# A change to a kernel

A Trainium2 kernel in Tile. Each change is traced through the code before it is run; then its result is given, and at the end why.

## The inputs

From the reference program:

~~~python
D_MODEL = 1024
BATCH = 1
SEQ = 256
DEPTH = 2
HEAD_DIM = 64
N_DIFF_HEADS = 4
DIFF_V_DIM = 2 * HEAD_DIM
DIFF_QK = N_DIFF_HEADS * 2 * HEAD_DIM
DIFF_WIDTH = N_DIFF_HEADS * DIFF_V_DIM
N_FOX_HEADS = 8
FOX_WIDTH = N_FOX_HEADS * HEAD_DIM
N_BUCKETS = 32
MAX_DISTANCE = 128
Q_BLOCK = 128
N_KEYS = 128
N_EXPERTS = N_KEYS * N_KEYS
PEER_HEADS = 8
PEER_TOPK = 16
PEER_QDIM = 256
PEER_HALF = PEER_QDIM // 2
TOKEN_BLOCK = 128
EPS = 1e-6
IN_SIZES = (DIFF_QK, DIFF_QK, DIFF_WIDTH, FOX_WIDTH, FOX_WIDTH, FOX_WIDTH, N_FOX_HEADS, D_MODEL, D_MODEL)
IN_WIDTH = sum(IN_SIZES)
CTX_LEN = 256
GRID_W = 64
N_MOD = 9
D_FF = 2816
FNET_GROUPS = 4
FNET_GROUP_DIM = 128
FNET_DIM = FNET_GROUPS * FNET_GROUP_DIM
NA_HEADS = 8
NA_HEAD_DIM = 64
NA_DIM = NA_HEADS * NA_HEAD_DIM
NA_KH = 8
NA_KW = 16
AB_IN_DIM = FNET_DIM + 3 * NA_DIM
AB_OUT_DIM = FNET_DIM + NA_DIM
MLA_HEADS = 8
MLA_NOPE = 128
MLA_ROPE = 64
MLA_V = 128
MLA_Q_RANK = 384
MLA_KV_RANK = 128
ROPE_BASE = 10000.0
def setup_inputs(seed=0):
    out = dict(first_inputs(seed))
    for name, value in second_inputs(seed + 1).items():
        if name != "x":
            out[name + "_2"] = value
    return out
def setup_inputs(seed=0):
    import zlib
    import numpy as np
    out = dict(_drawn_inputs(seed))
    spreads = {}
    factors = {'b_forget': 2.676,
     'diff_subln_g': 4.432,
     'norm2_g': 6.366,
     'final_norm_g': 2.815,
     'norm_g_2': 8.0,
     'ab_rpb_2': 8.0,
     'mla_g_q_2': 8.0,
     'mla_g_kv_2': 26.296,
     'final_g_2': 7.883}
    for name, (base, spread) in spreads.items():
        noise = np.random.default_rng([zlib.crc32(name.encode()), seed]).standard_normal(out[name].shape)
        drawn = base * np.exp(spread * noise) if base else spread * noise
        out[name] = __import__('jax').numpy.asarray(drawn.astype(out[name].dtype))
    for name, factor in factors.items():
        out[name] = (out[name] * factor).astype(out[name].dtype)
    return out
~~~

## The kernel

This version passes the check below. Parts that the changes do not touch are left out, as marked.

~~~python
import math
from contextlib import ExitStack
import concourse.bass as bass
import concourse.tile as tile
from concourse import mybir
F32 = mybir.dt.float32
F32R = mybir.dt.float32r
U32 = mybir.dt.uint32
AF = mybir.ActivationFunctionType
ALU = mybir.AluOpType
AX = mybir.AxisListType
NEG = -1.0e30
EPS = 1e-6
DEPTH = 2
DFF_CH = 22
ADA = dict(gate=5, norm2=0, na=9, ffn=3, mixe=3)
AHEAD, NAT, NAT0 = 17, 15, 10
SMB, SBB, PSM = 4, 4, (2, 1, 1)
MIXSPLIT = lambda nc, i: None
class Emit:
    def __init__(self, tc, ctx, a):
        self.tc, self.nc, self.ctx, self.a = tc, tc.nc, ctx, a
        nc = self.nc
        self.const = ctx.enter_context(tc.tile_pool(name="const", bufs=1))
        self.ring = ctx.enter_context(tc.tile_pool(name="ring", bufs=1))
        self.ps = ctx.enter_context(tc.tile_pool(name="psum", bufs=4, space=bass.MemoryType.PSUM))
        self.small = ctx.enter_context(tc.tile_pool(name="small", bufs=4))
    def sec(self, n):
        pass
    def phase_psum(self, es, name, **bufs):
        self.pp = es.enter_context(self.tc.tile_pool(name="ps_" + name, bufs=1, space=bass.MemoryType.PSUM,
                                                     reuse_waits="tile"))
        self.pbufs = bufs
    def psum(self, shape, tag):
        return self.pp.tile(shape, F32, tag=tag, name=tag, bufs=self.pbufs[tag])
    def psg(self, shape):
        return self.ps.tile(shape, F32, tag="A", name="A")
    def load(self, src, n):
        raw = self.ring.tile([128, 2048], F32, tag="raw", name="raw", bufs=3)
        self.nc.sync.dma_start(raw[:, :n], src)
        return raw
    def split(self, raw, n, eng=None):
        nc = self.nc
        hi = self.ring.tile([128, 2048], F32R, tag="hi", name="hi", bufs=2)
        lo = self.ring.tile([128, 2048], F32R, tag="lo", name="lo", bufs=2)
        for o in range(0, n, 1024):
            c = slice(o, min(n, o + 1024))
            nc.scalar.activation(hi[:, c], raw[:, c], AF.Copy)
            e = eng[o // 1024] if isinstance(eng, tuple) else eng or nc.vector
            e.tensor_tensor(lo[:, c], raw[:, c], hi[:, c].bitcast(F32), op=ALU.subtract)
        return hi, lo
    def weights(self, src, n, eng=None):
        return self.split(self.load(src, n), n, eng)
    def mm3(self, out, l, r, first, last):
        nc = self.nc
        nc.tensor.matmul(out, l[0], r[0], start=first, stop=False)
        nc.tensor.matmul(out, l[0], r[1], start=False, stop=False)
        nc.tensor.matmul(out, l[1], r[0], start=False, stop=last)
    def hilo(self, hi, lo, src):
        self.nc.scalar.activation(hi, src, AF.Copy)
        self.nc.vector.tensor_tensor(lo, src, hi.bitcast(F32), op=ALU.subtract)
    def rstd(self, ss, n, d):
        nc = self.nc
        m = self.small.tile([128, n], F32, tag="rm%d" % n, name="rm")
        nc.vector.tensor_scalar(m, ss, 1.0 / d, EPS, op0=ALU.mult, op1=ALU.add)
        r = self.small.tile([128, n], F32, tag="rr%d" % n, name="rr")
        nc.gpsimd.tensor_tensor(r, m, self.mhalf[:, :n], op=ALU.pow)
        return r
    def gbcast(self, pool, src, n, tag):
        t = pool.tile([128, n], F32, tag=tag, name=tag)
        self.nc.gpsimd.dma_start(t, src.partition_broadcast(128))
        return t
    def constants(self):
        nc, a, c = self.nc, self.a, self.const
        kp = c.tile([128, 364], F32, name="kpack")
# ... lines 76 to 83 left out
        self.iota = c.tile([128, 128], F32, name="iota")
        nc.gpsimd.iota(self.iota, pattern=[[1, 128]], base=0, channel_multiplier=0,
                       allow_small_or_imprecise_dtypes=True)
        self.ones = c.tile([128, 128], F32, name="ones")
        nc.vector.memset(self.ones, 1.0)
        self.mhalf = c.tile([128, 8], F32, name="mhalf")
        nc.vector.memset(self.mhalf, -0.5)
        self.mods = [c.tile([128, 72, 2], F32, name="mods%d" % l) for l in range(DEPTH)]
    def norm_tok(self, pool, X, g, hT, raw=None):
        nc = self.nc
        xg, dg = {}, []
        for tb in range(2):
            ss = []
            for b in range(2):
                c = slice(512 * b, 512 * b + 512)
                junk = pool.tile([128, 512], F32, tag="nsqj", name="nsqj", bufs=2)
                s_ = self.small.tile([128, 1], F32, tag="ss%d" % b, name="ss")
                nc.scalar.activation(junk, X[:, tb, c], AF.Square, accum_out=s_)
                ss.append(s_)
                xg[tb, b] = pool.tile([128, 512], F32, tag="njunk", name="xg", bufs=4)
                nc.vector.tensor_tensor(xg[tb, b], X[:, tb, c], g[:, c], op=ALU.mult)
            m0 = self.small.tile([128, 1], F32, tag="nm0", name="nm0")
            nc.vector.tensor_scalar(m0, ss[0], 1.0 / 1024, EPS, op0=ALU.mult, op1=ALU.add)
            m = self.small.tile([128, 1], F32, tag="nm1", name="nm1")
            nc.vector.tensor_scalar(m, ss[1], 1.0 / 1024, m0, op0=ALU.mult, op1=ALU.add)
            r = self.small.tile([128, 1], F32, tag="nr1", name="nr1")
            nc.gpsimd.tensor_tensor(r, m, self.mhalf[:, :1], op=ALU.pow)
            d = pool.tile([128, 128], F32, tag="ndiag", name="ndiag", bufs=2)
            nc.vector.tensor_scalar(d, self.ident, r, None, op0=ALU.mult)
            dg.append(d)
        for b in range(2):
            for tb in range(2):
                p = self.psg([128, 4, 128])
                for q in range(4):
                    nc.tensor.matmul(p[:, q, :], xg[tb, b][:, 128 * q:128 * q + 128], dg[tb], start=True, stop=True)
                sl = (slice(None), slice(4 * b, 4 * b + 4), slice(128 * tb, 128 * tb + 128))
                if hT is not None:
                    self.hilo(hT[0][sl], hT[1][sl], p)
                if raw is not None:
                    nc.vector.tensor_copy(raw[sl], p)
    def ada_setup(self):
        nc, a, c = self.nc, self.a, self.const
        self.ada_todo = [(l, nb) for l in range(DEPTH) for nb in range(18)]
        self.sc = c.tile([128, 8, 32], F32, name="adasc")
        nc.vector.memset(self.sc, 0.0)
        nc.scalar.activation(self.sc[:, :, 0:2], self.cv, AF.Silu)
    def ada(self, n):
        for _ in range(min(n, len(self.ada_todo))):
            self.ada_block(*self.ada_todo.pop(0))
    def ada_block(self, l, nb):
        nc, a = self.nc, self.a
        p = self.psg([128, 512])
        for kh in range(2):
            w = self.load(a["ada_w"][l, nb, kh], 2048)
            for cidx in range(4):
                nc.tensor.matmul(p[32 * cidx:32 * cidx + 32, :], self.sc[:, 4 * kh + cidx, :],
                                 w[:, 512 * cidx:512 * cidx + 512], start=kh == 0, stop=kh == 1,
                                 tile_position=(0, 32 * cidx))
        e = self.small.tile([128, 512], F32, tag="adae", name="adae", bufs=2)
        nc.scalar.activation(e, p, AF.Copy)
        p2 = self.psg([128, 4, 2])
        for q in range(4):
            nc.tensor.matmul(p2[:, q, :], e[:, 128 * q:128 * q + 128], self.adasel, start=True, stop=True)
        nc.vector.tensor_tensor(self.mods[l][:, 4 * nb:4 * nb + 4, :], p2,
                                self.adab[:, l, 4 * nb:4 * nb + 4].unsqueeze(2).to_broadcast([128, 4, 2]),
                                op=ALU.add)
    def softmax_rows(self, pool, ps, mask, nk, tag):
        nc = self.nc
        sb = pool.tile([128, 256], F32, tag=tag, name="sb", bufs=SBB)
        mx = pool.tile([128, 1], F32, tag="mx", name="mx", bufs=SMB)
        nc.vector.tensor_tensor_reduce(sb[:, :nk], ps, mask, 1.0, -3.0e38, ALU.add, ALU.max, mx)
        nm = pool.tile([128, 1], F32, tag="nm", name="nm", bufs=SMB)
        nc.vector.tensor_scalar(nm, mx, -1.0, None, op0=ALU.mult)
        s = pool.tile([128, 1], F32, tag="sm", name="sm", bufs=SMB)
        nc.scalar.activation(sb[:, :nk], sb[:, :nk], AF.Exp, bias=nm, accum_out=s)
        r = pool.tile([128, 1], F32, tag="sr", name="sr", bufs=SMB)
        nc.vector.reciprocal(r, s)
        return sb, r
    def mixer1(self, l, X):
        nc, a, tc = self.nc, self.a, self.tc
        lam_init = 0.8 - 0.6 * math.exp(-0.3 * l)
        with ExitStack() as es:
            P = es.enter_context(tc.tile_pool(name="mix%d" % l, bufs=1, reuse_waits="tile"))
            self.phase_psum(es, "mix%d" % l, S=PSM[0], T=PSM[1], Y=PSM[2])
            row = P.tile([128, 1424], F32, name="row")
            (nc.sync if l == 0 else nc.gpsimd).dma_start(row, a["mixrow"][l].partition_broadcast(128))
            g1, lam, subg, bfb = row[:, 0:1024], row[:, 1024:1280], row[:, 1280:1408], row[:, 1408:1424]
            pack = P.tile([128, 2560], F32, name="pack")
            nc.gpsimd.dma_start(pack, a["mixpack"][l])
            biasd = pack[:, 0:1536].rearrange("p (h k) -> p h k", h=4)
            maskf = pack[:, 1536:1920]
            tri = pack[:, 1920:2432].rearrange("p (b k) -> p b k", b=2)
            wffr = pack[:, 2432:2560].rearrange("p (k n) -> p k n", k=8)
            hT = (P.tile([128, 8, 256], F32R, name="hTh"), P.tile([128, 8, 256], F32R, name="hTl"))
            self.sec("m1norm")
            self.norm_tok(P, X, g1, hT)
            lp = P.tile([128, 2, 64], F32, name="lp")
            lv = lam.rearrange("p (a b d) -> p a b d", a=2, b=2)
            nc.vector.tensor_tensor(lp, lv[:, :, 0, :], lv[:, :, 1, :], op=ALU.mult)
            ls2 = P.tile([128, 2], F32, name="ls2")
            nc.vector.tensor_reduce(ls2, lp, axis=AX.X, op=ALU.add)
            nc.scalar.activation(ls2, ls2, AF.Exp)
            nlam = P.tile([128, 1], F32, name="nlam")
# ... lines 187 to 189 left out
            def fm_pair(i):
                w = self.weights(a["w_in_fm"][l, i], 2048, MIXSPLIT(nc, i))
                p = self.psg([128, 2, 256])
                for c in range(2):
                    for k in range(8):
                        o = (c * 8 + k) * 128
                        self.mm3(p[:, c, :], (w[0][:, o:o + 128], w[1][:, o:o + 128]),
                                 (hT[0][:, k, :], hT[1][:, k, :]), k == 0, k == 7)
                return p
            def tm_block(i):
                ps = [self.psg([128, 512]) for _ in range(2)]
                for kh in range(2):
                    w = self.weights(a["w_in_tm"][l, 2 * i + kh], 2048, MIXSPLIT(nc, 4 * i))
                    for tb in range(2):
                        for k4 in range(4):
                            k = 4 * kh + k4
                            ts = slice(128 * tb, 128 * tb + 128)
                            ws = slice(512 * k4, 512 * k4 + 512)
                            self.mm3(ps[tb], (hT[0][:, k, ts], hT[1][:, k, ts]), (w[0][:, ws], w[1][:, ws]),
                                     k == 0, k == 7)
                return ps
            qk = {}
            for nm in ("d", "f"):
                qT = P.tile([128, 4, 256], F32, name="qT" + nm)
                kP = P.tile([128, 4, 2, 256], F32, name="kP" + nm)
                nc.gpsimd.memset(kP[64:128, :, 0, :], 0.0)
                nc.gpsimd.memset(kP[0:64, :, 1, :], 0.0)
                qk[nm] = (qT, kP)
            vtok = {nm: P.tile([128, 2, 512], F32, name="v" + nm) for nm in ("d", "f")}
            self.sec("m1misc")
            def project(gi, nm):
# ... lines 221 to 225 left out
                for i in range(2):
                    p = fm_pair(4 * gi + 2 + i)
                    nc.vector.tensor_copy(kP[0:64, 2 * i:2 * i + 2, 0, :], p[0:64])
                    nc.vector.tensor_copy(kP[64:128, 2 * i:2 * i + 2, 1, :], p[64:128])
                ps = tm_block(gi)
                for tb in range(2):
                    nc.scalar.activation(vtok[nm][:, tb, :], ps[tb], AF.Copy)
            project(0, "d")
            wffh = P.tile([128, 8, 16], F32R, name="wffh")
            wffl = P.tile([128, 8, 16], F32R, name="wffl")
            self.hilo(wffh, wffl, wffr)
            pf = self.psum([128, 2, 16], "Y")
            for tb in range(2):
                for k in range(8):
                    ts = slice(128 * tb, 128 * tb + 128)
                    self.mm3(pf[:, tb, :], (hT[0][:, k, ts], hT[1][:, k, ts]),
                             (wffh[:, k, :], wffl[:, k, :]), k == 0, k == 7)
            sh = [128, 2, 16]
            z = P.tile(sh, F32, name="fz")
            nc.vector.tensor_tensor(z, pf, bfb.unsqueeze(1).to_broadcast(sh), op=ALU.add)
            az = P.tile(sh, F32, name="faz")
            nc.vector.scalar_tensor_tensor(az, z, -1.0, z, op0=ALU.mult, op1=ALU.max)
            ez = P.tile(sh, F32, name="fez")
            nc.scalar.activation(ez, az, AF.Exp, scale=-1.0)
            u1 = P.tile(sh, F32, name="fu1")
            nc.vector.tensor_scalar(u1, ez, 1.0, None, op0=ALU.add)
            d1 = P.tile(sh, F32, name="fd1")
            nc.vector.tensor_scalar(d1, u1, -1.0, None, op0=ALU.add)
            nc.vector.tensor_tensor(d1, ez, d1, op=ALU.subtract)
            ru = P.tile(sh, F32, name="fru")
            nc.vector.reciprocal(ru, u1)
            nc.vector.tensor_tensor(d1, d1, ru, op=ALU.mult)
            lu = P.tile(sh, F32, name="flu")
            nc.scalar.activation(lu, u1, AF.Ln)
            nc.vector.tensor_tensor(lu, lu, d1, op=ALU.add)
            lsg = P.tile([128, 2, 128], F32, name="flsg")
            nc.gpsimd.memset(lsg, 0.0)
            nc.vector.scalar_tensor_tensor(lsg[:, :, 0:16], z, 0.0, lu, op0=ALU.min, op1=ALU.subtract)
            pc = self.psum([128, 256], "Y")
            for tb in range(2):
                nc.tensor.matmul(pc, lsg[:, tb, :], tri[:, tb, :], start=tb == 0, stop=tb == 1)
            cT = P.tile([128, 256], F32, name="fcT")
            nc.scalar.activation(cT, pc, AF.Copy)
            yf = (P.tile([128, 4, 256], F32R, name="yfh"), P.tile([128, 4, 256], F32R, name="yfl"))
            yd = (P.tile([128, 4, 256], F32R, name="ydh"), P.tile([128, 4, 256], F32R, name="ydl"))
            self.sec("diff")
            qT, kP = qk["d"]
            for tb in range(2):
                nk = 128 * (tb + 1)
                ts = slice(128 * tb, 128 * tb + 128)
                po = self.psum([128, 4, 128], "Y")
                for h in range(4):
                    mk = biasd[:, h, 128 * tb:128 * tb + nk] if tb else biasd[:, h, 0:128]
                    p = self.psum([128, 2, 256], "S")
                    e = []
                    for m in range(2):
# ... lines 282 to 284 left out
                    nr = P.tile([128, 1], F32, tag="nr", name="nr", bufs=SMB)
# ... lines 286 to 288 left out
                    nc.vector.scalar_tensor_tensor(w[:, :nk], w[:, :nk], e[0][1], e[1][0][:, :nk],
                                                   op0=ALU.mult, op1=ALU.add)
                    pt = self.psum([128, 2, 128], "T")
                    for kb in range(tb + 1):
                        nc.tensor.transpose(pt[:, kb, :], w[:, 128 * kb:128 * kb + 128], self.ident)
                    wT = P.tile([128, 2, 128], F32, tag="wT", name="wT", bufs=4)
# ... lines 295 to 298 left out
                o = P.tile([128, 4, 128], F32, tag="njunk", name="do", bufs=4)
                nc.scalar.activation(o, po, AF.Copy)
                sq = P.tile([128, 4, 128], F32, tag="njunk", name="dsq", bufs=4)
                nc.vector.tensor_tensor(sq, o, o, op=ALU.mult)
                ss = self.small.tile([128, 4], F32, tag="ss4", name="ss4")
# ... lines 304 to 306 left out
                nc.vector.tensor_tensor(o, o, subg.unsqueeze(1).to_broadcast([128, 4, 128]), op=ALU.mult)
                pt = self.psum([128, 4, 128], "T")
                for h in range(4):
                    nc.tensor.transpose(pt[:, h, :], o[:, h, :], self.ident)
# ... lines 311 to 314 left out
            for tb in range(2):
                nk = 128 * (tb + 1)
                ts = slice(128 * tb, 128 * tb + 128)
                mk = maskf[:, 128 * tb:128 * tb + nk] if tb else maskf[:, 0:128]
                py = self.psum([128, 4, 128], "Y")
                for h in range(8):
                    p = self.psum([128, 256], "S")
                    dl = P.tile([128, 128], F32, tag="fdl", name="fdl", bufs=3)
                    nc.vector.tensor_scalar(dl, cT[:, ts], self.fsel[:, 0:1], self.fsel[:, 2 + h:3 + h],
                                            op0=ALU.mult, op1=ALU.add)
                    dr = P.tile([128, 256], F32, tag="fdr", name="fdr", bufs=3)
# ... lines 326 to 330 left out
                    nc.vector.tensor_scalar(sb[:, :nk], sb[:, :nk], r, None, op0=ALU.mult)
                    pt = self.psum([128, 2, 128], "T")
                    for kb in range(tb + 1):
                        nc.tensor.transpose(pt[:, kb, :], sb[:, 128 * kb:128 * kb + 128], self.ident)
                    wT = P.tile([128, 2, 128], F32, tag="wT", name="wT", bufs=4)
# ... lines 336 to 342 left out
            gab = P.tile([128, 16, 256], F32, name="gab")
            for i in range(8):
                p = fm_pair(8 + i)
                nc.vector.tensor_copy(gab[:, 2 * i:2 * i + 2, :], p)
                if i >= 8 - ADA["gate"]:
                    self.ada(1)
            for i in range(4):
                nc.scalar.activation(gab[:, 4 * i:4 * i + 4, :], gab[:, 4 * i:4 * i + 4, :], AF.Sigmoid)
            self.sec("do")
            mg = (P.tile([128, 8, 256], F32R, name="hTh"), P.tile([128, 8, 256], F32R, name="hTl"))
            td = P.tile([128, 8, 256], F32, name="kPd")
            for j, (nm, y) in enumerate((("w_do", yd), ("w_fo", yf))):
                for half in range(2):
                    w = self.weights(a[nm][l, half], 2048)
                    for q in range(0, 4, 2):
                        m = 4 * half + q
                        p = self.psg([128, 2, 256])
                        for z in range(2):
                            for k in range(4):
# ... lines 362 to 366 left out
                        else:
                            t = P.tile([128, 2, 256], F32, tag="mt", name="mt", bufs=2)
# ... lines 369 to 372 left out
            for dh in range(2):
                ps = [self.psg([128, 512]) for _ in range(2)]
                for kh in range(2):
                    w = self.weights(a["w_out"][l, 2 * dh + kh], 2048)
                    for tb in range(2):
                        ts = slice(128 * tb, 128 * tb + 128)
                        for k4 in range(4):
                            k = 4 * kh + k4
                            ws = slice(512 * k4, 512 * k4 + 512)
                            self.mm3(ps[tb], (mg[0][:, k, ts], mg[1][:, k, ts]), (w[0][:, ws], w[1][:, ws]),
                                     k == 0, k == 7)
                for tb in range(2):
                    xs = X[:, tb, 512 * dh:512 * dh + 512]
                    nc.vector.tensor_tensor(xs, ps[tb], xs, op=ALU.add)
    def peer(self, l, X, native_pairs, ahead):
        nc, a, tc = self.nc, self.a, self.tc
        with ExitStack() as es:
            P = es.enter_context(tc.tile_pool(name="peer%d" % l, bufs=1, reuse_waits="tile"))
            self.phase_psum(es, "peer%d" % l, S=1, T=1, U=2)
            hT = (P.tile([128, 8, 256], F32R, name="phTh"), P.tile([128, 8, 256], F32R, name="phTl"))
            idxT = P.tile([128, 3, 256], F32, name="idxT")
            def u_pair(pi):
                raw = self.load(a["expert_u"][l, pi], 2048)
                p = self.psum([128, 2, 256], "U")
                nat = pi < native_pairs
                if not nat:
                    w = self.split(raw, 2048)
                for c in range(2):
                    for k in range(8):
                        o = (c * 8 + k) * 128
                        if nat:
                            nc.tensor.matmul(p[:, c, :], raw[:, o:o + 128], hF[:, k, :], start=k == 0, stop=k == 7)
                        else:
                            self.mm3(p[:, c, :], (w[0][:, o:o + 128], w[1][:, o:o + 128]),
                                     (hT[0][:, k, :], hT[1][:, k, :]), k == 0, k == 7)
                act = P.tile([128, 2, 256], F32, tag="act", name="act", bufs=ahead)
                nc.scalar.activation(act, p, AF.Gelu)
                return act
            acts = {}
            hF = P.tile([128, 8, 256], F32, name="phF")
            with ExitStack() as es2:
                Q = es2.enter_context(tc.tile_pool(name="topk%d" % l, bufs=1, reuse_waits="tile"))
                g2 = self.gbcast(Q, a["norm2_g"][l], 1024, "g2")
                skT = Q.tile([128, 2, 128], F32, name="skT")
                nc.gpsimd.dma_start(skT, a["sub_keysT"][l])
                self.sec("norm2")
                self.norm_tok(Q, X, g2, hT)
                self.ada(ADA["norm2"])
                self.sec("query")
                S = [Q.tile([128, 16, 128], F32, name="S%d" % tb) for tb in range(2)]
                for i in range(8):
                    w = self.weights(a["w_query"][l, i], 2048, nc.gpsimd)
                    p = self.psg([128, 2, 256])
                    for c in range(2):
                        for k in range(8):
                            o = (c * 8 + k) * 128
                            self.mm3(p[:, c, :], (w[0][:, o:o + 128], w[1][:, o:o + 128]),
                                     (hT[0][:, k, :], hT[1][:, k, :]), k == 0, k == 7)
                    qT = Q.tile([128, 2, 256], F32, tag="qT", name="qT", bufs=2)
                    nc.scalar.activation(qT, p, AF.Copy)
                    p2 = self.psum([128, 2, 2, 128], "S")
                    for tb in range(2):
                        for c in range(2):
                            nc.tensor.matmul(p2[:, tb, c, :], qT[:, c, 128 * tb:128 * tb + 128], skT[:, c, :],
                                             start=True, stop=True)
                    for tb in range(2):
                        nc.scalar.activation(S[tb][:, 2 * i:2 * i + 2, :], p2[:, tb], AF.Copy)
                for b in range(2):
                    ks = slice(4 * b, 4 * b + 4)
                    nc.gpsimd.tensor_tensor(hF[:, ks, :], hT[0][:, ks, :].bitcast(F32), hT[1][:, ks, :].bitcast(F32),
                                            op=ALU.add)
                self.sec("nat0")
                for pi in range(NAT0):
                    acts[pi] = u_pair(pi)
                if l == DEPTH - 1:
                    while self.ada_todo and self.ada_todo[0][0] == 0:
                        self.ada(1)
                self.sec("topk")
                for tb in range(2):
                    V = Q.tile([128, 8, 2, 16], F32, tag="V", name="V", bufs=2)
                    I = Q.tile([128, 8, 2, 16], U32, tag="I", name="I", bufs=2)
                    for hp in range(16):
# ... lines 455 to 458 left out
                        s2 = Q.tile([128, 128], F32, tag="s2", name="s2", bufs=3)
# ... lines 460 to 462 left out
                    If = Q.tile([128, 8, 2, 16], F32, tag="If", name="If", bufs=2)
                    nc.vector.tensor_copy(If, I)
                    C = Q.tile([128, 8, 112], F32, tag="C", name="C", bufs=2)
                    for o, x0, nx, ny in ((0, 0, 4, 16), (64, 4, 12, 4)):
                        sh = [128, 8, nx, ny]
                        nc.vector.tensor_tensor(
                            C[:, :, o:o + nx * ny].rearrange("p h (x y) -> p h x y", x=nx),
                            V[:, :, 0, x0:x0 + nx].unsqueeze(3).to_broadcast(sh),
                            V[:, :, 1, 0:ny].unsqueeze(2).to_broadcast(sh), op=ALU.add)
                    B = Q.tile([128, 8, 16], F32, tag="B", name="B", bufs=2)
                    J = Q.tile([128, 8, 16], U32, tag="J", name="J", bufs=2)
                    for h in range(8):
                        nc.vector.max(B[:, h, 0:8], C[:, h, :])
                        nc.vector.max_index(J[:, h, 0:8], B[:, h, 0:8], C[:, h, :])
                        c2 = Q.tile([128, 112], F32, tag="c2", name="c2", bufs=3)
# ... lines 478 to 480 left out
                    ge = Q.tile([128, 8, 16], F32, tag="ge", name="ge", bufs=2)
                    nc.vector.tensor_tensor(ge, B, B[:, :, 0:1].to_broadcast([128, 8, 16]), op=ALU.subtract)
                    nc.scalar.activation(ge, ge, AF.Exp)
                    gs = self.small.tile([128, 8], F32, tag="gs", name="gs")
# ... lines 485 to 487 left out
                    sel = self.lookup(Q, J, If)
                    pt = self.psum([128, 3, 128], "T")
                    for z, t in enumerate((sel[0], sel[1], ge.rearrange("p h k -> p (h k)"))):
                        nc.tensor.transpose(pt[:, z, :], t, self.ident)
                    nc.scalar.activation(idxT[:, :, 128 * tb:128 * tb + 128], pt, AF.Copy)
            gpool = es.enter_context(tc.tile_pool(name="g%d" % l, bufs=1, reuse_waits="tile"))
            with ExitStack() as es2:
                Q = es2.enter_context(tc.tile_pool(name="gb%d" % l, bufs=1, reuse_waits="tile"))
                G = {}
                for gi in range(2):
                    G[gi] = gpool.tile([128, 32, 32, 8], F32, tag="G", name="G", bufs=2)
                self.sec("gbuild")
                for t0 in range(0, 256, 8):
                    st = Q.tile([128, 2, 32, 8], F32, tag="gst", name="gst", bufs=2)
                    tag = "lo" if (t0 // 8) % 2 else "hi"
                    oh = self.ring.tile([128, 2, 8, 128], F32, tag=tag, name="oh", bufs=2)
                    for hf in range(2):
                        sh = [128, 4, 128]
                        tt = t0 + 4 * hf
                        io = self.iota.unsqueeze(1).to_broadcast(sh)
                        oj, oi = oh[:, 0, 4 * hf:4 * hf + 4, :], oh[:, 1, 4 * hf:4 * hf + 4, :]
                        nc.vector.tensor_tensor(oj, io, idxT[:, 1, tt:tt + 4].unsqueeze(2).to_broadcast(sh),
                                                op=ALU.is_equal)
                        nc.vector.tensor_tensor(oi, io, idxT[:, 0, tt:tt + 4].unsqueeze(2).to_broadcast(sh),
                                                op=ALU.is_equal)
                        ng = 3 if hf else 2
                        sh2 = [128, ng, 128]
                        nc.gpsimd.tensor_tensor(oi[:, 0:ng, :], oi[:, 0:ng, :],
                                                idxT[:, 2, tt:tt + ng].unsqueeze(2).to_broadcast(sh2), op=ALU.mult)
                        for t in range(ng, 4):
                            nc.scalar.activation(oi[:, t, :], oi[:, t, :], AF.Copy, scale=idxT[:, 2, tt + t:tt + t + 1])
                        pg = self.psg([128, 4, 128])
                        for t in range(4):
                            nc.tensor.matmul(pg[:, t, :], oj[:, t, :], oi[:, t, :], start=True, stop=True)
# ... lines 522 to 529 left out
                self.sec("nat1")
                for pi in range(NAT0, native_pairs):
                    acts[pi] = u_pair(pi)
            self.sec("u2")
            for pi in range(native_pairs, min(ahead, 64)):
                acts[pi] = u_pair(pi)
            self.sec("pmain")
            acc = [[self.psg([128, 512]) for _ in range(2)] for _ in range(2)]
            R = es.enter_context(tc.tile_pool(name="pc%d" % l, bufs=2, reuse_waits="tile"))
            for pi in range(64):
                gi, go = divmod(2 * pi, 32)
                if gi >= 2 and go == 0:
                    gt = gpool.tile([128, 32, 32, 8], F32, tag="G", name="G", bufs=2)
                    nc.sync.dma_start(gt, self.gdram[l][gi - 2])
                    G[gi] = gt
                act = acts.pop(pi)
                av = act.rearrange("p c (g t) -> p c g t", t=8)
                nc.vector.tensor_tensor(av, av, G[gi][:, :, go:go + 2, :].rearrange("p g c t -> p c g t"), op=ALU.mult)
                ch = R.tile([128, 2, 256], F32R, tag="ch", name="ch")
                cl = R.tile([128, 2, 256], F32R, tag="cl", name="cl")
                self.hilo(ch, cl, act)
                w = self.weights(a["expert_v"][l, pi], 2048)
                for c in range(2):
                    for tb in range(2):
                        ts = slice(128 * tb, 128 * tb + 128)
                        for dh in range(2):
                            ws = slice(1024 * c + 512 * dh, 1024 * c + 512 * dh + 512)
                            self.mm3(acc[tb][dh], (ch[:, c, ts], cl[:, c, ts]), (w[0][:, ws], w[1][:, ws]),
                                     pi == 0 and c == 0, pi == 63 and c == 1)
                if pi + ahead < 64:
                    acts[pi + ahead] = u_pair(pi + ahead)
            for tb in range(2):
                for dh in range(2):
                    xs = X[:, tb, 512 * dh:512 * dh + 512]
                    nc.vector.tensor_tensor(xs, acc[tb][dh], xs, op=ALU.add)
    def lookup(self, Q, J, If):
        nc = self.nc
        Jv = J.rearrange("p h k -> p (h k)")
        D = Q.tile([128, 4, 128], U32, tag="D", name="D", bufs=2)
# ... lines 569 to 572 left out
        Df = Q.tile([128, 4, 128], F32, tag="Df", name="Df", bufs=2)
        nc.vector.tensor_copy(Df, D)
        nc.vector.tensor_scalar(Df[:, 2, :], Df[:, 2, :], 4.0, None, op0=ALU.add)
        Jf = Q.tile([128, 128], F32, tag="Jf", name="Jf", bufs=2)
        nc.vector.tensor_copy(Jf, Jv)
        nc.vector.tensor_scalar(Jf, Jf, 64.0, None, op0=ALU.is_ge)
        x = Q.tile([128, 2, 128], F32, tag="xy", name="xy", bufs=2)
# ... lines 580 to 582 left out
        sel = []
        sh = [128, 8, 16, 16]
        for z in range(2):
            eq = self.ring.tile(sh, F32, tag=("hi", "lo")[z], name="eq", bufs=2)
            nc.vector.tensor_tensor(eq.rearrange("p h k r -> p (h k) r"),
                                    x[:, z, :].unsqueeze(2).to_broadcast([128, 128, 16]),
                                    self.iota[:, 0:16].unsqueeze(1).to_broadcast([128, 128, 16]), op=ALU.is_equal)
            nc.gpsimd.tensor_tensor(eq, eq, If[:, :, z, :].unsqueeze(2).to_broadcast(sh), op=ALU.mult)
            t = Q.tile([128, 128], F32, tag="sel%d" % z, name="sel", bufs=2)
            nc.vector.tensor_reduce(t, eq.rearrange("p h k r -> p (h k) r"), axis=AX.X, op=ALU.add)
            sel.append(t)
        return sel
    def norm_fm(self, pool, XT, vs, gs, sh, hT):
        nc = self.nc
        for v in vs:
            cs = slice(256 * v, 256 * v + 256)
            for k in range(8):
                sq = self.np_.tile([128, 256], F32, tag="nsq", name="nsq", bufs=4)
# ... lines 601 to 603 left out
                else:
                    nacc = self.np_.tile([128, 256], F32, tag="nsq", name="nacc", bufs=4)
# ... lines 606 to 608 left out
            for k in range(8):
                xr = self.np_.tile([128, 256], F32, tag="nxr", name="nxr", bufs=2)
                nc.vector.tensor_tensor(xr, XT[:, k, cs], rb, op=ALU.mult)
                t = self.np_.tile([128, 256], F32, tag="nt", name="nt", bufs=3)
                nc.scalar.activation(t, xr, AF.Identity, scale=gs[:, k, v:v + 1], bias=sh[:, k, v:v + 1])
                self.hilo(hT[0][:, k, cs], hT[1][:, k, cs], t)
    def rstd_bcast(self, pool, sqs, d):
        nc = self.nc
        pss = self.psum([128, 2, 2], "T")
        n = len(sqs)
        for b in range(2):
# ... lines 620 to 622 left out
        r = self.rstd(pss[:, :, 0], 2, d)
        prb = self.psum([128, 256], "Y")
        for b in range(2):
            dg = self.np_.tile([128, 128], F32, tag="ndg", name="ndg", bufs=2)
# ... lines 627 to 629 left out
    def ffn(self, l, f, XT, hT, n):
        nc, a, tc = self.nc, self.a, self.tc
        with ExitStack() as es:
            P = es.enter_context(tc.tile_pool(name="ffn%d%d" % (l, f), bufs=1, reuse_waits="tile"))
            self.phase_psum(es, "ffn%d%d" % (l, f), D=2, T=1, Y=1)
            vs = (0, 1) if n == 512 else (0,)
            md = self.mods[l]
            i0 = 6 * f
            while self.ada_todo and self.ada_todo[0][0] <= l:
                self.ada(1)
            gs, sh, gt = self.mod_cols(P, l, i0, 2 * f, 0.5)
            self.norm_fm(P, XT, vs, gs, sh, hT)
            self.ada(ADA["ffn"])
            for half in range(2):
                ah = P.tile([128, 11, n], F32R, tag="ah", name="ah")
                al = P.tile([128, 11, n], F32R, tag="al", name="al")
                for j in range(11):
                    w = self.weights(a["ffn_gu"][l, f, 11 * half + j], 2048)
                    pp = [self.psg([128, n]) for _ in range(2)]
                    for z in range(2):
                        for k in range(8):
# ... lines 651 to 653 left out
                    s = P.tile([128, n], F32, tag="fs", name="fs", bufs=2)
                    nc.scalar.activation(s, pp[0], AF.Silu)
                    t = P.tile([128, n], F32, tag="ft", name="ft", bufs=2)
                    nc.vector.tensor_tensor(t, pp[1], s, op=ALU.mult)
                    self.hilo(ah[:, j, :], al[:, j, :], t)
                for m in range(8):
                    w = self.weights(a["ffn_dn"][l, f, half, m], 11 * 128)
                    p = self.psum([128, n], "D")
                    for j in range(11):
                        self.mm3(p, (w[0][:, 128 * j:128 * j + 128], w[1][:, 128 * j:128 * j + 128]),
                                 (ah[:, j, :], al[:, j, :]), j == 0, j == 10)
                    self.residual(XT, m, p, gt, vs)
    def residual(self, XT, m, p, gt, vs):
        for v in vs:
            cs = slice(256 * v, 256 * v + 256)
            self.nc.vector.scalar_tensor_tensor(XT[:, m, cs], p[:, cs], gt[:, m, v:v + 1], XT[:, m, cs],
                                                op0=ALU.mult, op1=ALU.add)
    def mod_cols(self, P, l, i0, gi, gscale):
        nc = self.nc
        md = self.mods[l]
        sh = md[:, 8 * i0:8 * i0 + 8, :]
        gs = self.np_.tile([128, 8, 2], F32, tag="gs", name="gs", bufs=2)
        nc.vector.scalar_tensor_tensor(gs, md[:, 8 * (i0 + 1):8 * (i0 + 2), :], 1.0,
# ... lines 677 to 679 left out
        if gscale != 1.0:
            g2 = self.np_.tile([128, 8, 2], F32, tag="gt", name="gt", bufs=2)
            nc.vector.tensor_scalar(g2, gt, gscale, None, op0=ALU.mult)
            gt = g2
        return gs, sh, gt
    def fm_chunk(self, p, w, c, K, hT, n, cstride=None):
        for k in range(K):
            o = (c * K + k) * 128
            self.mm3(p, (w[0][:, o:o + 128], w[1][:, o:o + 128]), (hT[0][:, k, :n], hT[1][:, k, :n]),
                     k == 0, k == K - 1)
    def attn_probs(self, P, p, nk, scale, bias=None):
        nc = self.nc
        sb = P.tile([128, 512], F32, tag="pe", name="pe", bufs=3)
        mx = P.tile([128, 1], F32, tag="mx", name="mx", bufs=SMB)
        nm = P.tile([128, 1], F32, tag="nm", name="nm", bufs=SMB)
        s = P.tile([128, 1], F32, tag="sm", name="sm", bufs=SMB)
# ... lines 696 to 699 left out
        else:
            m0 = P.tile([128, 1], F32, tag="m0", name="m0")
# ... lines 702 to 704 left out
            s2 = P.tile([128, 1], F32, tag="sm2", name="sm2")
# ... lines 706 to 708 left out
        r = P.tile([128, 1], F32, tag="sr", name="sr", bufs=SMB)
# ... lines 710 to 712 left out
    def probs_T(self, PT, sb, nkb, qb):
        nc = self.nc
        pt = self.psum([128, 4, 128], "T")
        for kb in range(nkb):
            nc.tensor.transpose(pt[:, kb, :], sb[:, 128 * kb:128 * kb + 128], self.ident)
        nc.scalar.activation(PT[:, :nkb, 128 * qb:128 * qb + 128], pt[:, :nkb, :], AF.Copy)
    def mixer_even(self, l, XT, hT):
        nc, a, tc = self.nc, self.a, self.tc
        with ExitStack() as es:
            P = es.enter_context(tc.tile_pool(name="mixe", bufs=1, reuse_waits="tile"))
            self.phase_psum(es, "mixe", S=2, T=1, Y=1)
            gs, sh, gt = self.mod_cols(P, l, 3, 1, 1.0)
            self.norm_fm(P, XT, (0, 1), gs, sh, hT)
            self.ada(ADA["mixe"])
            dft = P.tile([128, 1280], F32, name="dft")
            nc.gpsimd.dma_start(dft, a["k_dft"])
            dftd = dft[:, 0:256]
            dftn = dft[:, 256:1280].rearrange("p (z b n) -> p z b n", z=2, b=2)
            uT = P.tile([128, 4, 512], F32, name="uT")
            qT = P.tile([128, 4, 512], F32, name="nqT")
            kP = P.tile([128, 4, 2, 512], F32, name="nkP")
            nc.gpsimd.memset(kP[64:128, :, 0, :], 0.0)
            nc.gpsimd.memset(kP[0:64, :, 1, :], 0.0)
            v = P.tile([128, 4, 512], F32, name="nv")
            for i in range(6):
                w = self.weights(a["ab_in_fm"][i], 2048)
                for c in range(2):
                    p = self.psg([128, 512])
                    self.fm_chunk(p, w, c, 8, hT, 512)
                    j = (2 * i + c) % 4
                    if i < 2:
                        nc.scalar.activation(uT[:, j, :], p, AF.Copy)
                    elif i < 4:
                        nc.scalar.activation(qT[:, j, :], p, AF.Copy, scale=0.125)
                    else:
                        nc.vector.tensor_copy(kP[0:64, j, 0, :], p[0:64])
                        nc.vector.tensor_copy(kP[64:128, j, 1, :], p[64:128])
            pv = [self.psg([128, 512]) for _ in range(4)]
            for kh in range(2):
                w = self.weights(a["ab_in_v"][kh], 2048)
                for tb in range(4):
                    ts = slice(128 * tb, 128 * tb + 128)
# ... lines 755 to 762 left out
            for g in range(4):
                rt = P.tile([128, 4, 256], F32, tag="rt", name="rt", bufs=2)
                for nb in range(4):
                    p = self.psg([128, 256])
                    nc.tensor.matmul(p, uT[:, g, 128 * nb:128 * nb + 128], dftd, start=True, stop=True)
                    nc.vector.tensor_copy(rt[:, nb, :], p)
                p = self.psg([128, 2, 256])
                for s_ in range(2):
                    for j in range(4):
                        nb, z = divmod(j, 2)
                        nc.tensor.matmul(p[:, s_, :], rt[:, 2 * s_ + nb, 128 * z:128 * z + 128], dftn[:, z, nb, :],
                                         start=j == 0, stop=j == 3)
                yy = p.rearrange("p s n -> p (s n)")
                self.hilo(y[0][:, g, :], y[1][:, g, :], yy)
            self.ada(ADA["na"])
            for c in range(4):
                bias = P.tile([128, 2, 2, 256], F32, tag="nab", name="nab", bufs=2)
# ... lines 780 to 782 left out
                for hh in range(2):
                    h = 2 * c + hh
                    o = 64 * hh
                    PT = P.tile([128, 4, 256], F32, tag="PT", name="PT", bufs=2)
# ... lines 787 to 794 left out
                    PT = P.tile([128, 4, 256], F32, tag="PT", name="PT", bufs=2)
# ... lines 796 to 813 left out
    def rms_split(self, P, ch, nch, n, g, d, dst):
        nc = self.nc
        for b in range(n // 256):
            cs = slice(256 * b, 256 * b + 256)
            sqs = []
            for k in range(nch):
                sq = self.np_.tile([128, 256], F32, tag="nsq", name="nsq", bufs=4)
# ... lines 821 to 823 left out
            for k in range(nch):
                t = self.np_.tile([128, 256], F32, tag="nt", name="nt", bufs=3)
                nc.vector.scalar_tensor_tensor(t, ch[:, k, cs], g[:, k:k + 1], rb, op0=ALU.mult, op1=ALU.mult)
                self.hilo(dst[0][:, k, cs], dst[1][:, k, cs], t)
    def mixer_odd(self, l, XT, hT):
        nc, a, tc = self.nc, self.a, self.tc
        scale = 192.0 ** -0.5
        with ExitStack() as es:
            P = es.enter_context(tc.tile_pool(name="mixo", bufs=1, reuse_waits="tile"))
# ... lines 833 to 835 left out
            mp = P.tile([128, 644], F32, name="mlapack")
# ... lines 837 to 840 left out
            zq = P.tile([128, 3, 256], F32, name="zq")
            zkv = P.tile([128, 1, 512], F32, name="zkv")
            zr = P.tile([128, 512], F32, name="zr")
# ... lines 844 to 852 left out
            cq = (P.tile([128, 3, 256], F32R, name="cqh"), P.tile([128, 3, 256], F32R, name="cql"))
            ckv = (P.tile([128, 1, 512], F32R, name="ckvh"), P.tile([128, 1, 512], F32R, name="ckvl"))
            self.rms_split(P, zkv, 1, 512, gq[:, 3:4], 128, ckv)
            self.rms_split(P, zq, 3, 256, gq[:, 0:3], 384, cq)
            kr = P.tile([128, 2, 512], F32, name="krP")
            nc.gpsimd.memset(kr[64:128, 0, :], 0.0)
            nc.gpsimd.memset(kr[0:64, 1, :], 0.0)
            def rot(dst, src):
                p = self.psum([128, 256], "S")
                nc.tensor.matmul(p, perm, src, start=True, stop=True)
                t = self.np_.tile([128, 256], F32, tag="nsq", name="rott", bufs=4)
                nc.vector.tensor_tensor(t, p, rope[:, 1, :], op=ALU.mult)
                nc.vector.tensor_tensor(dst, src, rope[:, 0, :], op=ALU.mult)
                nc.vector.tensor_tensor(dst, dst, t, op=ALU.add)
            zl = P.tile([128, 256], F32, name="zl")
# ... lines 868 to 872 left out
            kn = P.tile([128, 8, 512], F32, name="kn")
            v = P.tile([128, 4, 1024], F32, name="mv")
            qn = P.tile([128, 8, 256], F32, name="qn")
            qr = P.tile([128, 4, 256], F32, name="qr")
# ... lines 877 to 889 left out
            for i in range(3):
                w = self.weights(a["mla_uq"][i], 1536)
                for c in range(4):
# ... lines 893 to 897 left out
                    else:
                        t = self.np_.tile([128, 256], F32, tag="nt", name="qrr", bufs=3)
# ... lines 900 to 902 left out
            for h in range(8):
                PT = P.tile([128, 4, 256], F32, tag="PT", name="PT", bufs=2)
# ... lines 905 to 921 left out
    def run(self):
        nc, a, tc, ctx = self.nc, self.a, self.tc, self.ctx
        dpool = ctx.enter_context(tc.tile_pool(name="gdram", bufs=1, space=bass.MemoryType.DRAM))
        self.gdram = [dpool.tile([2, 128, 32, 32, 8], F32, name="gd%d" % l) for l in range(DEPTH)]
        with ExitStack() as es:
            P = es.enter_context(tc.tile_pool(name="x", bufs=1))
            X = P.tile([128, 2, 1024], F32, name="X")
# ... lines 929 to 935 left out
            xt_pool = ctx.enter_context(tc.tile_pool(name="xt", bufs=1, side="right"))
            XT = xt_pool.tile([128, 8, 512], F32, name="XT")
            nc.gpsimd.dma_start(XT[:, :, 256:512], a["ctxT"])
            with ExitStack() as es2:
                N = es2.enter_context(tc.tile_pool(name="fin1", bufs=1, reuse_waits="tile"))
                fg = self.gbcast(N, a["final_norm_g"], 1024, "fg")
                self.norm_tok(N, X, fg, None, XT)
        H = ctx.enter_context(tc.tile_pool(name="h2", bufs=1))
        self.np_ = ctx.enter_context(tc.tile_pool(name="n2", bufs=1))
        def hbuf():
            return (H.tile([128, 8, 512], F32R, tag="h2h", name="h2h"), H.tile([128, 8, 512], F32R, tag="h2l", name="h2l"))
# ... lines 947 to 950 left out
        with ExitStack() as es:
            P = es.enter_context(tc.tile_pool(name="fin2", bufs=1, reuse_waits="tile"))
# ... lines 953 to 955 left out
            for k in range(8):
                sq = self.np_.tile([128, 256], F32, tag="nsq", name="nsq", bufs=4)
# ... lines 958 to 960 left out
                else:
                    nacc = self.np_.tile([128, 256], F32, tag="nsq", name="nacc", bufs=4)
# ... lines 963 to 965 left out
            o = P.tile([128, 8, 256], F32, name="o")
# ... lines 967 to 970 left out
def prep(inp):
    import numpy as np
    f = np.float32
    A = {}
    g = {k: np.asarray(v) for k, v in inp.items()}
    def fm(w):
        K, M = w.shape[0] // 128, w.shape[1] // 128
        t = w.reshape(K, 128, M // 2, 2, 128).transpose(2, 1, 3, 0, 4)
        return np.ascontiguousarray(t).reshape(M // 2, 128, 2 * K * 128)
    def tm(w):
        n = w.shape[1] // 512
        t = w.reshape(2, 4, 128, n, 512).transpose(3, 0, 2, 1, 4)
        return np.ascontiguousarray(t).reshape(2 * n, 128, 2048)
# ... lines 984 to 997 left out
        A[n] = g[n]
# ... lines 999 to 1056 left out
    nb = np.where(ok[None], g["ab_rpb_2"][0][:, ri, ci], f(NEG)).astype(f)
# ... lines 1058 to 1091 left out
def fm4(np, w):
    t = w.reshape(4, 128, 2, 4, 128).transpose(2, 1, 3, 0, 4)
    return np.ascontiguousarray(t).reshape(2, 128, 2048)
def kernel(**inputs):
# ... lines 1096 to 1100 left out
    a = {k[3:]: nc.dram_tensor(k, v.shape, mybir.dt.from_np(v.dtype), kind="ExternalInput").ap()
         for k, v in arrays.items()}
    a["out"] = nc.dram_tensor("out", (1024, 256), F32, kind="ExternalOutput").ap()
# ... lines 1104 to 1108 left out
~~~

## The check

Each version is built for the chip and then run in the instruction-level simulator with its race detector on. The run must end, and the outputs must be finite and agree with the reference within bounds. A version can fail by a data race, a semaphore race, a deadlock, NaN or inf, wrong values, a read of memory that it has not written, or a refusal by the build. The simulator fills memory that was never written with NaN and refuses most reads of bytes that still belong to an earlier tile. Tile gives a tile its slot at its first write; tiles of one tag take their slots in the order in which the code first writes them, while other ready work may be reordered; a deadlock over slots is found when the kernel is built. The race detector takes semaphore waits and drains, with what follows from them, as order. Queue order serves between TensorE's matmuls and transposes, except in the row-tile case below; on another engine it does not order a compute instruction's write after an earlier compute instruction's read, whatever the distance. It also counts as data races, when nothing orders them, two engines on one PSUM bank and 32-partition quadrant, reads included; two matmuls from different row tiles of one tiling mode into one bank and quadrant; and two Pool instructions in which different Q7 cores both read or both write the same 16 partitions, the cores being counted from each operand's start partition. A wait on an engine's compute instruction covers its earlier compute instructions. Most reads of SBUF or PSUM bytes last written under another tensor's name are refused, padding included.

## Change 1, to the kernel above

~~~diff
--- before.py
+++ after.py
@@ -13,9 +13,10 @@
 EPS = 1e-6
 DEPTH = 2
 DFF_CH = 22
-ADA = dict(gate=5, norm2=0, na=9, ffn=3, mixe=3)
+ADA = dict(main=5, gate=3, norm2=1, na=9, ffn=3, mixe=3)
 AHEAD, NAT, NAT0 = 17, 15, 10
 SMB, SBB, PSM = 4, 4, (2, 1, 1)
+QSPLIT = lambda nc, i: nc.gpsimd if i >= 2 else None
 MIXSPLIT = lambda nc, i: None
 class Emit:
     def __init__(self, tc, ctx, a):
@@ -421,7 +422,7 @@
                 self.sec("query")
                 S = [Q.tile([128, 16, 128], F32, name="S%d" % tb) for tb in range(2)]
                 for i in range(8):
-                    w = self.weights(a["w_query"][l, i], 2048, nc.gpsimd)
+                    w = self.weights(a["w_query"][l, i], 2048, QSPLIT(nc, i))
                     p = self.psg([128, 2, 256])
                     for c in range(2):
                         for k in range(8):
@@ -556,6 +557,8 @@
                             ws = slice(1024 * c + 512 * dh, 1024 * c + 512 * dh + 512)
                             self.mm3(acc[tb][dh], (ch[:, c, ts], cl[:, c, ts]), (w[0][:, ws], w[1][:, ws]),
                                      pi == 0 and c == 0, pi == 63 and c == 1)
+                if pi % ADA["main"] == ADA["main"] - 1 and l < DEPTH - 1:
+                    self.ada(1)
                 if pi + ahead < 64:
                     acts[pi + ahead] = u_pair(pi + ahead)
             for tb in range(2):
~~~

### Trace

1. Hunk by hunk.
 - `ADA`: `gate` goes 5 to 3, `norm2` 0 to 1, and a new key `main=5` appears. These counts control calls of `ada_block`, which uses ring tag "raw" (bufs=3), PSUM tag "A" (bufs=4), small tag "adae", and `mods[l]`.
 - `QSPLIT`: a new lambda, giving Pool for i >= 2 and None otherwise.
 - Query loop: the engine of the lo subtract, writing ring tag "lo".
 - `pmain` loop: `self.ada(1)` when `pi % 5 == 4` and `l < 1`, placed between the acc matmuls and the next `u_pair`.

2. Gate count. `if i >= 8 - ADA["gate"]` is now true for i = 5, 6, 7, so three blocks per mixer1 instead of five. Each `ada_block` takes `p` and `p2` from tag "A". At that point in mixer1 only `fm_pair`'s `p` is live, and `nc.vector.tensor_copy(gab[...], p)` has already read it. Slots come free and the order is sound.

3. `norm2` count. `self.ada(ADA["norm2"])` follows `norm_tok`, whose last `p` tiles are read by `hilo`. Tag "A" drains there: `e` is read out of `p`, and `p2` by the Vector add. No tile of tag "A" is held across that call, so the block can finish.

4. `QSPLIT`. For i = 0, 1 the argument is None, and in `split` the expression `eng or nc.vector` gives Vector. Its operands are `raw`, `hi.bitcast(F32)` and `lo`, all in SBUF from partition 0, so both SBUF inputs start in one quadrant. For i >= 2 the Pool form is as before, with no PSUM operand. `eng` is not a tuple, so no indexing occurs. Legal in both cases.

5. New call in `pmain`: is any work left in `ada_todo`? The list starts with 2 * 18 = 36 entries. Printed calls before peer 0's loop amount to three (gate) and one (norm2). The `while` at `if l == DEPTH - 1` does not run for l = 0. Part of `run` is left out, but later code still expects layer-0 entries at l = 1 (`self.ada_todo[0][0] == 0`). On the printed lines 32 entries remain, so the call at pi = 4 emits a block.

6. Which slots of tag "A" are free at pi = 4? `acc = [[self.psg([128, 512]) for _ in range(2)] for _ in range(2)]` makes four tiles of tag "A". All four are first written at pi = 0, c = 0, through `mm3(acc[tb][dh], ...)` for tb, dh in {0,1}. The pool has `bufs=4`, so all its slots are taken. They are last read after the loop by `nc.vector.tensor_tensor(xs, acc[tb][dh], xs, op=ALU.add)`, which needs the matmuls of pi = 63. `u_pair` uses tag "U" of another pool and frees nothing here.
 PSUM totals 8 banks: A 4, S 1, T 1, U 2. No spare bank exists either.

7. At pi = 4, `ada_block` asks `p = self.psg([128, 512])`, the fifth tile of tag "A". Its first write is the matmul `p[32 * cidx:...]` with `start=kh == 0`. It needs an acc slot released, hence the final add, hence the matmuls of pi = 5..63.

8. Could the scheduler put off the ada matmuls and let the remaining acc matmuls go first? Follow tag "raw", bufs=3. The block's two loads (kh = 0, 1) take two slots, which only its blocked matmuls release. One slot remains for `u_pair(21)`, `expert_v` 5, `u_pair(22)` and so on, in order; those can turn over through `split` up to pi = 9. At pi = 9 the second block's kh = 0 load must be first written before the load of `u_pair(26)` and that of `expert_v` 10. It takes the third slot, and its matmul waits on tag "A" behind the first block's `p`. The kh = 1 load has no slot. Every later `raw` tile is behind it, so `self.weights(a["expert_v"][l, 10], 2048)` never loads, the acc matmuls of pi = 10 never run, and acc is never released. The cycle closes even with the freest reordering.

9. Remaining points. The trips would be pi = 4, 9, ..., 59, twelve in all. The column-tile matmuls of `ada_block` write the quadrants at `32 * cidx`, and their operands all start at partition 0, so no row tiles collide. `adae` has bufs=2 and is not reached here. At l = 1 the guard is false, so the problem is confined to l = 0.

10. Weighing. The query and count edits close. The new call inside `pmain` needs a fifth "A" tile while four accumulators hold all four slots until after the loop, and tag "raw" bars postponement. This is met on every schedule, while the slots are assigned and before any value is computed. The forecast is a slot deadlock found when the kernel is built.

Verdict before the run: it deadlocks (chance of passing: 2 in 100).

### Result

The version deadlocked.

~~~text
DeadlockException: Deadlock detected!
Tile G_9593 (needed by I-9594, InstDMACopy from kernel.py::544) is waiting for a slot of tag 'G' (without tag= or offset=, a tile's tag is its name) of pool 'g0' (bufs=2); all of that tag's slots are held by G_3693, G_8051.
Tile A_5274 (needed by I-5277, InstMatmult from kernel.py::140) is waiting for a slot of tag 'A' (without tag= or offset=, a tile's tag is its name) of pool 'psum' (bufs=4); all of that tag's slots are held by A_4846, A_4847, A_4848, A_4849.
Tile raw_5782 (needed by I-5783, InstDMACopy from kernel.py::41) is waiting for a slot of tag 'raw' (without tag= or offset=, a tile's tag is its name) of pool 'ring' (bufs=3); all of that tag's slots are held by raw_5275, raw_5281, raw_5776.
Tile ch_6048 (needed by I-6050, InstActivation from kernel.py::61) is waiting for a slot of tag 'ch' (without tag= or offset=, a tile's tag is its name) of pool 'pc0' (bufs=2); all of that tag's slots are held by ch_5856, ch_5952.
If the tiles on a line above must be live at the same time, raise bufs= for their tag or give some of them another tag.
  line 1107, in kernel: with tile.TileContext(nc, schedule_with_timeline_sim=True) as tc, ExitStack() as ctx:
~~~

## Trying a fix

Steps 6 to 8 found it. A_4846 to A_4849 are the four `acc` tiles and A_5274 is the ada block's `p`. raw_5275 and raw_5281 are its two loads, raw_5776 the second block's first, and raw_5782 its waiting `kh = 1` load.

~~~diff
--- before.py
+++ after.py
@@ -129,10 +129,10 @@
         nc.vector.memset(self.sc, 0.0)
         nc.scalar.activation(self.sc[:, :, 0:2], self.cv, AF.Silu)
-    def ada(self, n):
+    def ada(self, n, idle=False):
         for _ in range(min(n, len(self.ada_todo))):
-            self.ada_block(*self.ada_todo.pop(0))
-    def ada_block(self, l, nb):
+            self.ada_block(*self.ada_todo.pop(0), idle)
+    def ada_block(self, l, nb, idle):
         nc, a = self.nc, self.a
-        p = self.psg([128, 512])
+        p = self.psum([128, 512], "S") if idle else self.psg([128, 512])
         for kh in range(2):
             w = self.load(a["ada_w"][l, nb, kh], 2048)
@@ -143,5 +143,5 @@
         e = self.small.tile([128, 512], F32, tag="adae", name="adae", bufs=2)
         nc.scalar.activation(e, p, AF.Copy)
-        p2 = self.psg([128, 4, 2])
+        p2 = self.psum([128, 4, 2], "T") if idle else self.psg([128, 4, 2])
         for q in range(4):
             nc.tensor.matmul(p2[:, q, :], e[:, 128 * q:128 * q + 128], self.adasel, start=True, stop=True)
@@ -559,5 +559,5 @@
                                      pi == 0 and c == 0, pi == 63 and c == 1)
                 if pi % ADA["main"] == ADA["main"] - 1 and l < DEPTH - 1:
-                    self.ada(1)
+                    self.ada(1, True)
                 if pi + ahead < 64:
                     acts[pi + ahead] = u_pair(pi + ahead)
~~~

In `pmain` the peer pool's one-bank tags "S" and "T" have finished their query and top-k work. `p` fills one bank and `p2` fits in the other, so the total stays at 8 banks and no ada block waits for `acc`. Its matmuls then release both "raw" slots. Each "S" or "T" tile waits only for the previous block's evacuation. The remaining risk is a hidden fault in the interleaved order of loads, which looks small. Chance of passing: 90 in 100.

The patched version passed the check.

The run confirms that the build finds no slot deadlock and the check passes; the patched version was not run on a chip. The patch cures the fault and keeps the change whole. "waits only for the previous block's evacuation" is false for the first block, whose tiles wait for the query and top-k users. `QSPLIT` and the counts were not tested alone.

## Why change 1 failed

The deciding rule, from the code, the stated check and the message, is that a slot returns only after its tile's last use, and tiles of one tag take slots in the order in which the code first writes them. Before the change no printed `ada` call stood between the first write of `acc` and its last read, so no block needed an "A" slot while the accumulators held them all.

On a chip. The build stops while the instructions are being ordered, so no program exists and nothing reaches a chip.

The trace in hindsight. The forecast was right. Steps 6 to 8 decided it: steps 6 and 7 show that the block waits for `acc`, and step 8 shows that the "raw" slots keep the loop from finishing without it. Recounted: calls at i = 5, 6, 7; 36 - 4 = 32 blocks left; twelve trips from pi = 4 to 59; PSUM 4 + 1 + 1 + 2 = 8 banks. Step 5 rested partly on left-out lines of `run`; the message settles that a block was emitted. The patched version passed with all its calls in place, which agrees with the weighing in step 10 that the query and count edits close.

To carry over. When a call is added to or moved into a loop that holds accumulators, count the slots of every tag its callee takes against the tiles live until the loop ends. Then check whether loads already issued for the blocked call hold the shared ring that the loop needs to finish.
